# A change to a kernel

A Trainium2 kernel in raw Bass. Each change is traced through the code before it is run; then its result is given, and at the end why.

## The inputs

From the reference program:

~~~python
D_MODEL = 1024
BATCH = 1
SEQ = 128
DEPTH = 2
DEC_BATCH = 1
DEC_SEQ = 512
PAST_LEN = 128
GRID_W = 64
EPS = 1e-6
ROPE_BASE = 10000.0
Q_BLOCK = 128
N_BRANCH = 4
BRANCH_W = D_MODEL // 4
NA_HEADS = 4
NA_HEAD_DIM = 64
NA_KH = 8
NA_KW = 16
MLA_HEADS = 4
MLA_NOPE = 64
MLA_ROPE = 32
MLA_V = 64
MLA_Q_RANK = 384
MLA_KV_RANK = 256
DF_HEADS = 4
DF_HD = 32
DF_V = 64
SSM_HEADS = 4
SSM_P = 64
SSM_GROUPS = 2
SSM_N = 64
SSM_CONV = 3
SSM_CHUNK = 128
SSM_CONV_DIM = SSM_HEADS * SSM_P + 2 * SSM_GROUPS * SSM_N
N_EXPERTS = 16
EXPERT_FF = 1024
CAP_FACTOR = 2
IN_WIDTHS = (NA_HEADS * NA_HEAD_DIM, NA_HEADS * NA_HEAD_DIM, NA_HEADS * NA_HEAD_DIM,
             MLA_Q_RANK, MLA_KV_RANK, MLA_ROPE,
             DF_HEADS * 2 * DF_HD, DF_HEADS * 2 * DF_HD, DF_HEADS * DF_V,
             SSM_HEADS * SSM_P, SSM_HEADS * SSM_P, SSM_GROUPS * SSM_N, SSM_GROUPS * SSM_N, 2 * SSM_HEADS,
             N_BRANCH * D_MODEL)
IN_WIDTH = sum(IN_WIDTHS)
~~~

The reference program's inputs, by name, type and shape:

~~~text
x_prompt: float32 [1, 128, 1024]
x_sample: float32 [1, 512, 1024]
cache_na_k: float32 [1, 2, 128, 4, 64]
cache_na_v: float32 [1, 2, 128, 4, 64]
cache_mla_ckv: float32 [1, 2, 128, 256]
cache_mla_krope: float32 [1, 2, 128, 32]
cache_df_k: float32 [1, 2, 128, 4, 2, 32]
cache_df_v: float32 [1, 2, 128, 4, 64]
state_ssm: float32 [1, 2, 2, 4, 64, 64]
c: float32 [1, 1024]
c_ctx: float32 [1024]
mod_w: float32 [2, 1024, 6144]
mod_b: float32 [2, 6144]
norm1_g: float32 [2, 1024]
norm2_g: float32 [2, 1024]
w_in: float32 [2, 1024, 7080]
na_rel_bias: float32 [2, 4, 15, 31]
mla_q_norm_g: float32 [2, 384]
mla_kv_norm_g: float32 [2, 256]
mla_w_uq: float32 [2, 384, 384]
mla_w_ukv: float32 [2, 256, 512]
df_lambda: float32 [2, 4, 32]
df_subln_g: float32 [2, 64]
ssm_conv_w: float32 [2, 3, 512]
ssm_conv_b: float32 [2, 512]
ssm_dt_bias: float32 [2, 2, 4]
ssm_a_log: float32 [2, 2, 4]
ssm_d: float32 [2, 4]
ssm_norm_g: float32 [2, 256]
w_branch: float32 [2, 4, 256, 1024]
w_out: float32 [2, 1024, 1024]
router_w: float32 [2, 1024, 16]
exp_w_gate: float32 [2, 16, 1024, 1024]
exp_w_up: float32 [2, 16, 1024, 1024]
exp_w_down: float32 [2, 16, 1024, 1024]
final_norm_g: float32 [1024]
~~~

## The kernel

This version passes the check below. Parts that the changes do not touch are left out, as marked.

~~~python
import math
from contextlib import ExitStack, contextmanager
import numpy as np
# ... lines 4 to 9 stand in the diff
P = 128
D = 1024
KD = D // P
SAMPLE, PROMPT, CTX = 512, 128, 128
T = SAMPLE + PROMPT
NT = T // P
KEYS = SAMPLE + CTX + PROMPT
OWN_P = SAMPLE + CTX
# ... lines 18 to 22 left out
NE = 16
FF = 1024
CAP_S, CAP_P = 2 * SAMPLE // NE, 2 * PROMPT // NE
SLOTS = CAP_S + CAP_P
# ... lines 27 to 33 left out
GROUPS = ((0, 0, SAMPLE), (1, SAMPLE, T))
class Count:
    def __init__(self, sem):
        self.sem, self.n = sem, 0
    def mark(self, ins):
        self.n += 1
        ins.then_inc(self.sem, 1)
        return self.n
    def link(self, eng, ins):
        self.mark(ins)
        eng.wait_ge(self.sem, self.n)
class Load:
    def __init__(self, sem):
        self.sem, self.n = sem, 0
    def start(self, eng, out, in_):
        self.n += 1
        eng.dma_start(out, in_).then_inc(self.sem, 16)
# ... lines 51 to 54 left out
def stage(nc):
    with ExitStack() as own:
        sems = []
        def sem(name):
            s = own.enter_context(nc.semaphore(name))
            sems.append(s.num)
            return s
        def sb(name, shape, dt=F32):
            return own.enter_context(nc.sbuf_tensor(name, shape, dt))
        block = ExitStack()
        b = block.enter_context(nc.Block())
        yield b, sem, sb
        block.close()
        nc.all_engine_barrier(sems_to_clear=range(min(sems), max(sems) + 1))
def layer_row(ap, layer):
    names = " ".join(f"d{i}" for i in range(len(ap.shape) - 1))
    first, rest = ("d0", names.split(" ", 1)[1] if " " in names else "")
    return ap[bass.ds(layer, 1)].rearrange(f"l {names} -> (l {first}) {rest}".strip())
def chunk_columns(vec):
    return vec.rearrange("(c p) -> p c", p=P)
# ... lines 75 to 82 stand in the diff
V_END = V_LI + 2
FEATURE_CHUNKS = 20
M_V = FEATURE_CHUNKS * P
M_DT = M_V + 512
M_END = M_DT + 8
K_NA, K_DF, K_CKV, K_KR, K_N = 0, 2, 4, 6, 7
SXW = T + 4
SX_S, SX_P = 1, SAMPLE + 3
def pcol(t):
    return t * P if t < NT - 1 else SAMPLE + 2
def build(nc, io):
    with ExitStack() as whole:
        def sb(name, shape, dt=F32):
            return whole.enter_context(nc.sbuf_tensor(name, shape, dt))
        g = {}
        g["ps"] = whole.enter_context(nc.psum_tensor("ps", [P, 8, 512], F32))
        g["cst"] = sb("cst", [P, C_END])
        g["x"] = sb("x", [P, KD, T])
        g["h"] = sb("h", [P, KD, T])
        g["vec"] = sb("vec", [P, V_END])
        g["cond"] = sb("cond", [P, KD, 2])
        g["mod"] = sb("mod", [P, 48, 2])
# ... lines 105 to 110 stand in the diff
            norm(nc, g, "n1", g["gs1"], g["mod"][:, 0:8, :])
            with ExitStack() as mix:
                def mb(name, shape, dt=F32):
                    g[name] = mix.enter_context(nc.sbuf_tensor(name, shape, dt))
                mb("br", [P, 4, 2, T])
                with ExitStack() as heads:
                    def hb(name, shape, dt=F32):
                        g[name] = heads.enter_context(nc.sbuf_tensor(name, shape, dt))
# ... lines 119 to 124 left out
                    with ExitStack() as lat:
                        for name, shape in (("cq", [P, 3, T]), ("qn", [P, 2, T]), ("qr", [P, T]),
                                            ("kn", [P, 2, KEYS]), ("mv", [P, 6, 256])):
                            g[name] = lat.enter_context(nc.sbuf_tensor(name, shape, F32))
                        projections(nc, io, g, layer)
                        latent_heads(nc, io, g, layer)
                        attention(nc, io, g, layer)
                    ssm(nc, io, g, layer)
# ... lines 133 to 142 stand in the diff
        start_loads = Load(sem("start_loads"))
        @block.sync
        def _(sp):
            start_loads.start(sp, g["cst"][:], io["cst"])
            start_loads.start(sp, g["x"][:], io["x"])
            start_loads.start(sp, g["cond"][:], io["cond"])
            start_loads.start(sp, g["fin"][:], io["fin"])
            sp.wait_ge(start_loads.sem, start_loads.total)
def modulation(nc, io, g, layer):
    ps, vec, mod, cst = g["ps"], g["vec"], g["mod"], g["cst"]
    NCH, RING = 12, 4
    with stage(nc) as (block, sem, sb):
# ... lines 155 to 159 left out
        rows = sb("mod_rows", [2, NCH * 512])
# ... lines 161 to 164 left out
        src = layer_row(io["mod_w"], layer).rearrange("(k p) n -> p k n", p=P)
        @block.sync
        def _(sp):
            sp.dma_start(vec[:], layer_row(io["vec"], layer)).then_inc(vec_loaded, 16)
            for n in range(NCH):
                if n >= RING:
                    sp.wait_ge(chunk_done, n - RING + 1)
                sp.dma_start(w[:, n % RING], src[:, :, n * 512:(n + 1) * 512]).then_inc(w_loaded[n % RING], 16)
        @block.scalar
        def _(act):
            act.activation(e[:], g["cond"][:], ACT.Exp, scale=-1.0).then_inc(exp_done, 1)
        @block.tensor
        def _(pe):
# ... lines 178 to 195 left out
        def _(v):
# ... lines 197 to 200 left out
            for n in range(NCH):
                v.wait_ge(chunk_done, n + 1)
                v.tensor_copy(rows[:, n * 512:(n + 1) * 512], ps[0:2, n % 4, :]).then_inc(rows_done, 1)
# ... lines 204 to 211 left out
def norm(nc, g, name, gain, shift):
    ps, x, h, cst = g["ps"], g["x"], g["h"], g["cst"]
    with stage(nc) as (block, sem, sb):
# ... lines 215 to 222 left out
        def _(act):
# ... lines 224 to 239 left out
        def _(pe):
            for k in range(KD):
                pe.wait_ge(sq_ready, k + 1)
                pe.matmul(ps[:, 0, :], cst[:, C_ONE:C_ONE + P], sq[:, k % 2, 0:SAMPLE], start=(k == 0), stop=(k == KD - 1))
                pe.matmul(ps[:, 1, 0:PROMPT], cst[:, C_ONE:C_ONE + P], sq[:, k % 2, SAMPLE:T],
                          start=(k == 0), stop=(k == KD - 1)).then_inc(sq_used, 1)
        @block.vector
        def _(v):
            v.wait_ge(sq_used, KD)
            v.tensor_scalar(ms[:], ps[:, 0:2].rearrange("p a b -> p (a b)")[:, 0:T], 1.0 / D, EPS, ALU.mult, ALU.add).then_inc(ms_ready, 1)
            v.wait_ge(root_ready, 1)
            v.reciprocal(rstd[:], root[:]).then_inc(rstd_ready, 1)
            v.wait_ge(rstd_ready, 1)
            for k in range(KD):
                if k >= 2:
                    v.wait_ge(h_ready, k - 1)
                if shift is None:
                    v.scalar_tensor_tensor(out=xn[:, k % 2], in0=x[:, k], scalar=gain[:, k:k + 1], in1=rstd[:],
                                           op0=ALU.mult, op1=ALU.mult).then_inc(xn_ready, 1)
                else:
                    v.tensor_tensor(xn[:, k % 2], x[:, k], rstd[:], ALU.mult).then_inc(xn_ready, 1)
def projections(nc, io, g, layer):
    ps, h = g["ps"], g["h"]
# ... lines 263 to 274 left out
    with stage(nc) as (block, sem, sb):
# ... lines 276 to 280 left out
        src = layer_row(io["w_mix"], layer).rearrange("(k p) n -> p k n", p=P)
        ctx = Load(ctx_loaded)
        @block.sync
        def _(sp):
            for n in range(LOADS):
                if n >= RING:
                    sp.wait_ge(chunk_done, 4 * (n - RING + 1))
                sp.dma_start(w[:, n % RING], src[:, :, n * 512:(n + 1) * 512]).then_inc(w_loaded[n % RING], 16)
                if n == 0:
                    ctx.start(sp, kt[:, :, SAMPLE:OWN_P], layer_row(io["ctx_k"], layer))
                    ctx.start(sp, v_sb[:, 4, :], layer_row(io["ctx_v"], layer))
                    sp.dma_start(wdt[:], src[:, :, M_DT:M_END]).then_inc(dt_w_loaded, 16)
            sp.wait_ge(ctx_loaded, ctx.total)
        @block.tensor
        def _(pe):
# ... lines 296 to 321 left out
        def copy_out(eng, odd, copy, done):
            for i in range(FEATURE_CHUNKS + NT):
                if i % 2 != odd:
                    continue
                eng.wait_ge(chunk_done, i + 1)
# ... lines 327 to 337 left out
                last.then_inc(done, 1)
        @block.vector
        def _(v):
            copy_out(v, 0, v.tensor_copy, copied_v)
        @block.scalar
        def _(act):
            copy_out(act, 1, lambda o, i: act.activation(o, i, ACT.Copy), copied_a)
        @block.gpsimd
        def _(pool):
            pool.memset(sx[:, :, 0:1], 0.0)
            pool.memset(sx[:, :, SX_S + SAMPLE:SX_P], 0.0)
            pool.memset(sx[:, :, SXW - 1:SXW], 0.0).then_inc(pads, 1)
def latent_heads(nc, io, g, layer):
    ps, cst, vec, kt, qt, cq = g["ps"], g["cst"], g["vec"], g["kt"], g["qt"], g["cq"]
    qn, qr, kn, mv = g["qn"], g["qr"], g["kn"], g["mv"]
    SPLIT = ((0, SAMPLE, 0), (SAMPLE, T, OWN_P))
    def pair(b, n=T):
        return ps[:, b:b + 2].rearrange("p a b -> p (a b)")[:, 0:n]
    with stage(nc) as (block, sem, sb):
# ... lines 357 to 368 left out
        up_done, up_copied, turned, rotated = (
            sem(n) for n in ("up_done", "up_copied", "turned", "rotated"))
        units = []
        for c in range(3):
            dst = qn[:, c, :] if c < 2 else qr[:]
# ... lines 374 to 385 left out
        def _(sp):
            up.start(sp, wuq[:], layer_row(io["w_uq"], layer).rearrange("(k p) n -> p k n", p=P))
            up.start(sp, wukv[:], layer_row(io["w_ukv"], layer).rearrange("(k p) n -> p k n", p=P))
            sp.wait_ge(normed.sem, 1 + 3 + 4)
            sp.dma_start(layer_row(io["new_k"], layer), kt[:, :, OWN_P:KEYS]).then_inc(out_done, 16)
            sp.dma_start(layer_row(io["new_v"], layer), g["v"][:, 5, :]).then_inc(out_done, 16)
            sp.wait_ge(out_done, 32)
        @block.scalar
        def _(act):
            for c in range(3):
                act.activation(sq[:, c, :], cq[:, c, :], ACT.Square)
            for c in range(2):
                for a, z, ka in SPLIT:
                    last = act.activation(sq[:, 3 + c, a:z], kt[:, K_CKV + c, ka:ka + z - a], ACT.Square)
            last.then_inc(sq_ready, 1)
            act.wait_ge(ms_ready, 2)
            act.activation(root[:], ms[:], ACT.Sqrt).then_inc(root_ready, 1)
            for i in range(NU):
                act.wait_ge(up_done, i + 1)
                for dst, a, z in units[i][0]:
                    act.activation(dst, pair(2 * (i % 3), z), ACT.Copy).then_inc(up_copied, 1)
        @block.tensor
        def _(pe):
# ... lines 409 to 432 left out
        def _(v):
# ... lines 434 to 441 left out
            for c in range(2):
                for a, z, ka in SPLIT:
                    dst = kt[:, K_CKV + c, ka:ka + z - a]
# ... lines 445 to 454 left out
def attention(nc, io, g, layer):
    ps, cst, vec, kt, qt, br = g["ps"], g["cst"], g["vec"], g["kt"], g["qt"], g["br"]
    qn, qr, kn, mv, vv = g["qn"], g["qr"], g["kn"], g["mv"], g["v"]
    NA, MLA, DF = range(3)
    units = []
    for branch in (NA, MLA, DF):
        for hd in range(HEADS):
            lo, c = 64 * (hd % 2), hd // 2
            for t in range(NT):
                for comp in range(2 if branch == DF else 1):
# ... lines 465 to 474 left out
                    units.append(dict(branch=branch, hd=hd, t=t, comp=comp, parts=parts, vals=vals,
                                      scale=(64 ** -0.5, 96 ** -0.5, 32 ** -0.5)[branch],
                                      biased=branch == NA and t < NT - 1,
                                      first=comp == 0, last=branch != DF or comp == 1,
# ... lines 479 to 487 left out
    def out_place(u):
        x = units[u]
        lo = 64 * (x["hd"] % 2)
        return (br[lo:lo + 64, x["branch"], x["hd"] // 2, x["t"] * P:(x["t"] + 1) * P],
                ps[lo:lo + 64, 6 + outs[u] % 2, 0:P])
    with stage(nc) as (block, sem, sb):
# ... lines 494 to 516 left out
        chain = Count(sem("attention_vector_chain"))
        @block.sync
        def _(sp):
            sp.dma_start(bias[:], layer_row(io["bias"], layer)).then_inc(bias_loaded, 16)
        @block.tensor
        def _(pe):
            def score(u):
# ... lines 524 to 527 left out
                for a in range(k0, k1, 512):
                    z = min(a + 512, k1)
                    dst = scores(u, z - k0)[:, a - k0:z - k0]
# ... lines 531 to 593 left out
        def _(v):
# ... lines 595 to 605 left out
            def maximum(u):
# ... lines 607 to 612 left out
                if x["biased"]:
# ... lines 614 to 617 left out
                    chain.link(v, v.tensor_scalar(biased[:, u % 2, SAMPLE:n], src[:, SAMPLE:n], x["scale"], None, ALU.mult))
                    src = biased[:, u % 2, 0:n]
# ... lines 620 to 632 left out
            def copy_out(u):
                if units[u]["last"]:
                    v.wait_ge(out_done, u + 1)
                    dst, src = out_place(u)
# ... lines 637 to 651 left out
def ssm(nc, io, g, layer):
    ps, cst, vec, sx, sz, br = g["ps"], g["cst"], g["vec"], g["sx"], g["sz"], g["br"]
# ... lines 654 to 656 left out
    with stage(nc) as (block, sem, sb):
# ... lines 658 to 672 left out
        wd = sb("w_dif", [P, 4])
# ... lines 674 to 685 left out
        chain = Count(sem("ssm_vector_chain"))
# ... lines 687 to 689 left out
        def _(sp):
            sp.dma_start(state[:, 0], layer_row(io["state"], layer)).then_inc(state_loaded, 16)
            sp.wait_ge(y_added, 2 * NS)
            sp.dma_start(layer_row(io["new_state"], layer), state[:, 1]).then_inc(state_out, 16)
            sp.wait_ge(state_out, 16)
        @block.scalar
        def _(act):
# ... lines 697 to 721 left out
        def _(pe):
# ... lines 723 to 734 left out
            for t in range(NT):
                if t >= 1:
                    pe.wait_ge(bc_read, t)
                for gr in range(2):
                    lo = 64 * gr
# ... lines 740 to 743 left out
            for s, (dr, t) in enumerate(steps):
# ... lines 745 to 750 left out
                for hd in range(4):
                    lo, gl = 64 * (hd % 2), 64 * (hd // 2)
                    dst = ps[lo:lo + 64, 5 + 2 * (hd // 2), 0:P]
# ... lines 754 to 763 left out
        def _(v):
# ... lines 765 to 768 left out
            for c in range(4):
# ... lines 770 to 772 left out
                ins = v.scalar_tensor_tensor(out=xc[:, c], in0=sx[:, c, 2:2 + CW], scalar=w[2], in1=xc[:, c], op0=ALU.mult, op1=ALU.add)
# ... lines 774 to 778 left out
            v.tensor_scalar(dte[:], dte[:], 1.0, None, ALU.add).then_inc(dt_one, 1)
# ... lines 780 to 810 left out
            for s, (dr, t) in enumerate(steps):
# ... lines 812 to 814 left out
                v.tensor_copy(arep[:], a8[:, t, heads].unsqueeze(2).broadcast_to([P, 4, P])).then_inc(rep_ready, 1)
                v.wait_ge(dec_ready, 2 * s + 1)
                v.tensor_tensor(wd[:], along[:, :, lc], nac[:, t, heads], ALU.add).then_inc(wd_ready, 1)
# ... lines 818 to 824 left out
                for gr in range(2):
                    lo = 64 * gr
# ... lines 827 to 829 left out
                v.tensor_tensor(mm[:].rearrange("p (a b) c -> p a b c", a=2), dec[:].rearrange("p (a b) c -> p a b c", a=2),
                                gm[:, t, dr].unsqueeze(2).broadcast_to([P, 2, 2, P]), ALU.mult).then_inc(mix_ready, 1)
                v.wait_ge(y_done, s + 1)
                yt = y[:, :, t * P:(t + 1) * P]
                v.tensor_tensor(yt, yt, ps[:, 5:8:2, 0:P], ALU.add).then_inc(y_added, 1)
                for gr in range(2):
                    lo = 64 * gr
                    for m in range(2):
                        hd = 2 * gr + m
                        st = state[lo:lo + 64, t // 4, dr, m, :]
                        ins = v.scalar_tensor_tensor(out=st, in0=st, scalar=e0[lo:lo + 64, hd, lc:lc + 1],
# ... lines 841 to 848 left out
            v.tensor_scalar(yms[:], ps[:, 0:2].rearrange("p a b -> p (a b)")[:, 0:T], 1.0 / 256, EPS, ALU.mult, ALU.add).then_inc(yms_ready, 1)
# ... lines 850 to 854 left out
def merge(nc, io, g, layer):
    ps, x, h, br, mod = g["ps"], g["x"], g["h"], g["br"], g["mod"]
# ... lines 857 to 860 left out
    def pair(b):
        return ps[:, b:b + 2].rearrange("p a b -> p (a b)")[:, 0:T]
    with stage(nc) as (block, sem, sb):
        w = sb("merge_w", [P, RING, KD, 512])
        wb = sb("merge_wb", [P, 2, 2, D])
        eg = sb("gate_exp", [P, 2, T])
# ... lines 867 to 870 left out
        gate_done, proj_done, exp_done, gated, out_done, x_added = (
            sem("merge_" + n) for n in ("gate_done", "proj_done", "exp_done", "gated", "out_done", "x_added"))
        chain = Count(sem("merge_vector_chain"))
# ... lines 874 to 877 left out
        def _(sp):
            for i in range(10):
                if i >= RING:
                    sp.wait_ge(proj_done, 4 * (i - RING + 1))
                src = w_gate[:, :, i * 512:(i + 1) * 512] if i < 8 else w_out[:, :, (i - 8) * 512:(i - 7) * 512]
                sp.dma_start(w[:, i % RING], src).then_inc(w_loaded[i % RING], 16)
                if i < 8 and i % 2 == 0:
                    n = i // 2
                    if n >= 2:
                        sp.wait_ge(proj_done, 8 * (n - 1))
                    sp.dma_start(wb[:, n % 2], w_branch[n]).then_inc(wb_loaded[n % 2], 16)
        @block.tensor
        def _(pe):
            for u, (n, d) in enumerate(units):
# ... lines 892 to 902 left out
                last.then_inc(gate_done, 1)
# ... lines 904 to 912 left out
            for d in range(KD):
# ... lines 914 to 916 left out
                if d >= 4:
                    pe.wait_ge(x_added, d - 3)
# ... lines 919 to 924 left out
        def _(act):
            for u in range(NU):
                act.wait_ge(gate_done, u + 1)
                if u >= 2:
                    act.wait_ge(gated, u - 1)
                act.activation(eg[:, u % 2], pair(2 * (u % 2)), ACT.Exp, scale=-1.0).then_inc(exp_done, 1)
        @block.vector
        def _(v):
            for u, (n, d) in enumerate(units):
# ... lines 934 to 937 left out
                dst = mix[:, d] if n == 0 else prod[:, u % 2]
                v.tensor_tensor(dst, pair(4 + 2 * (u % 2)), eg[:, u % 2], ALU.mult).then_inc(gated, 1)
# ... lines 940 to 943 left out
            for d in range(KD):
# ... lines 945 to 948 left out
                last.then_inc(x_added, 1)
def router(nc, io, g, layer):
    ps, cst, h, htok, pos, aff = g["ps"], g["cst"], g["h"], g["htok"], g["pos"], g["aff"]
    with stage(nc) as (block, sem, sb):
# ... lines 953 to 963 left out
        rw_loaded, logits_done, tok_turned, tok_copied, arg_ready, exp_done, aff_ready, aff_turned, slot_ready, slot_turned = (
            sem("router_" + n) for n in ("w_loaded", "logits_done", "tok_turned", "tok_copied", "arg_ready", "exp_done",
                                         "aff_ready", "aff_turned", "slot_ready", "slot_turned"))
        chain = Count(sem("router_vector_chain"))
        @block.sync
        def _(sp):
            sp.dma_start(rw[:], layer_row(io["router_w"], layer).rearrange("(k p) n -> p k n", p=P)).then_inc(rw_loaded, 16)
        @block.tensor
        def _(pe):
# ... lines 973 to 978 left out
            for t in range(NT):
# ... lines 980 to 984 left out
                last.then_inc(tok_turned, 1)
# ... lines 986 to 994 left out
        def _(act):
            act.wait_ge(arg_ready, 1)
            act.activation(e[:], e[:], ACT.Exp).then_inc(exp_done, 1)
            for t in range(NT):
                act.wait_ge(tok_turned, t + 1)
                act.activation(htok[:, t, :], ps[:, 2 * (t % 2):2 * (t % 2) + 2].rearrange("p a b -> p (a b)"),
                               ACT.Copy).then_inc(tok_copied, 1)
        @block.vector
# ... lines 1003 to 1010 stand in the diff
            v.tensor_tensor(e[:], logits, mx[:].unsqueeze(2).broadcast_to([P, NT, NE]), ALU.subtract).then_inc(arg_ready, 1)
            v.wait_ge(exp_done, 1)
            link(v.tensor_reduce(su[:], e[:], AXX, ALU.add))
            link(v.reciprocal(rc[:], su[:]))
            v.tensor_tensor(aff[:, :, 0:NE], e[:], rc[:].unsqueeze(2).broadcast_to([P, NT, NE]), ALU.mult).then_inc(aff_ready, 1)
            v.wait_ge(aff_turned, 1)
            link(v.tensor_copy(left[:], ps[0:NE, 4:6].rearrange("p a b -> p (a b)")[:, 0:T]))
# ... lines 1018 to 1025 left out
            v.tensor_scalar(slot[:], slot[:], -1.0, None, ALU.add).then_inc(slot_ready, 1)
            v.wait_ge(slot_turned, 1)
            chain.mark(v.tensor_copy(pos[:, :, 0:NE], ps[:, 7, 0:NT * NE].rearrange("p (a b) -> p a b", a=NT)))
class LoopCount:
    def __init__(self, sem, i, per, base=0):
        self.sem, self.i, self.per, self.base, self.n = sem, i, per, base, 0
    def mark(self, ins):
        self.n += 1
        ins.then_inc(self.sem, 1)
# ... lines 1035 to 1177 stand in the diff
        y_out = sem("y_out")
        @block.sync
        def _(sp):
            sp.dma_start(io["y"], g["h"][:]).then_inc(y_out, 16)
            sp.wait_ge(y_out, 16)
def constants():
    c = np.zeros((P, C_END), np.float32)
    i, j = np.arange(P)[:, None], np.arange(P)[None, :]
# ... lines 1186 to 1193 left out
    start = np.clip(col - 8, 0, GRID_W - 16)
    c[:, C_WIN:C_WIN + GRID_W] = np.where((kc >= start) & (kc < start + 16), 0.0, -1e30)
    quarter = ROPE // 4
    inv = (10000.0 ** (-np.arange(quarter, dtype=np.float32) / quarter)).astype(np.float32)
    f = (np.arange(P) % ROPE) // 2
    tok = np.arange(SAMPLE)
    at = np.where(f[:, None] < quarter, (tok // GRID_W)[None, :], (tok % GRID_W)[None, :]).astype(np.float32)
# ... lines 1201 to 1206 stand in the diff
    def feat(x, chunks):
        return x.reshape(x.shape[0], chunks, P).transpose(2, 1, 0)
    def cols(x):
        return x.reshape(L, -1, P).transpose(0, 2, 1)
    def everywhere(x):
        x = x.reshape(L, 1, -1)
        return np.broadcast_to(x, (L, P, x.shape[2]))
# ... lines 1214 to 1219 left out
    o["vec"] = np.concatenate([
        cols(a["mod_b"]), cols(a["norm1_g"]), cols(a["norm2_g"]), cols(a["mla_q_norm_g"]), cols(a["mla_kv_norm_g"]),
        np.tile(a["df_subln_g"], (1, 2))[:, :, None], cw, cols(a["ssm_conv_b"]), everywhere(a["ssm_dt_bias"]),
# ... lines 1223 to 1234 left out
    rows = []
# ... lines 1236 to 1253 left out
def collect(r):
# ... lines 1255 to 1260 left out
    return (y[None, SAMPLE:], y[None, :SAMPLE], keys(K_NA, 2).reshape(1, L, PROMPT, HEADS, 64),
            nv[:, :, :256].reshape(1, L, PROMPT, HEADS, 64), keys(K_CKV, 2), keys(K_KR, 1)[..., :ROPE],
            keys(K_DF, 2).reshape(1, L, PROMPT, HEADS, 2, 32), nv[:, :, 256:].reshape(1, L, PROMPT, HEADS, 64), state)
def kernel(**inputs):
    import concourse.bacc as bacc
    from concourse.bass_utils import run_bass_kernel_spmd
    arrays = lay_out({n: np.asarray(v) for n, v in inputs.items()})
    nc = bacc.Bacc("TRN2", target_bir_lowering=False, num_devices=1)
# ... lines 1269 to 1274 stand in the diff
~~~

## The check

Each version is built for the chip and then run in the instruction-level simulator with its race detector on. The run must end, and the outputs must be finite and agree with the reference within bounds. A version can fail by a data race, a semaphore race, a deadlock, NaN or inf, wrong values, a read of memory that it has not written, or a refusal by the build. The simulator fills memory that was never written with NaN and refuses most reads of bytes that still belong to an earlier tile.

## Change 1, to the kernel above

~~~diff
--- before.py
+++ after.py
@@ -4,6 +4,7 @@
 import concourse.bass as bass
 from concourse import mybir
 F32 = mybir.dt.float32
+F32R = mybir.dt.float32r
 ALU = mybir.AluOpType
 ACT = mybir.ActivationFunctionType
 AXX = mybir.AxisListType.X
@@ -75,8 +76,8 @@
 C_ID, C_LE, C_GE, C_ROT, C_BLK, C_ONE, C_SLOT, C_WIN = 0, 128, 256, 384, 512, 640, 768, 768 + SLOTS
 C_COS = C_WIN + GRID_W
 C_SIN = C_COS + SAMPLE
-C_LAM = C_SIN + SAMPLE
-C_END = C_LAM + 1
+C_TOK = C_SIN + SAMPLE
+C_END = C_TOK + NT
 V_MODB, V_N1, V_N2, V_QG, V_KVG, V_SUB, V_CW, V_CB, V_DTB, V_ALOG, V_SD, V_SG, V_LAM = (
     0, 48, 56, 64, 67, 69, 70, 82, 86, 94, 102, 104, 106)
 V_LI = V_LAM + 128
@@ -105,6 +106,8 @@
         g["gs1"] = sb("gs1", [P, KD, 2])
         g["gs2"] = sb("gs2", [P, KD, 2])
         g["fin"] = sb("fin", [P, KD])
+        g["xe_loaded"] = [whole.enter_context(nc.semaphore(f"xe_loaded{i}")) for i in range(2)]
+        g["rows_added"] = whole.enter_context(nc.semaphore("rows_added"))
         begin(nc, io, g)
         with nc.Fori(0, DEPTH) as layer:
             modulation(nc, io, g, layer)
@@ -133,10 +136,15 @@
                 merge(nc, io, g, layer)
             norm(nc, g, "n2", g["gs2"], g["mod"][:, 24:32, :])
             with ExitStack() as moe:
-                for name, shape in (("htok", [P, NT, D]), ("pos", [P, NT, NE + 1]), ("aff", [P, NT, NE + 1])):
-                    g[name] = moe.enter_context(nc.sbuf_tensor(name, shape, F32))
-                router(nc, io, g, layer)
+                for name, shape, dt in (("rows", [SLOTS, NE], mybir.dt.uint32), ("weight", [SLOTS, NE], F32)):
+                    g[name] = moe.enter_context(nc.sbuf_tensor(name, shape, dt))
+                with ExitStack() as route:
+                    for name, shape in (("htok", [P, NT, D]), ("pos", [P, NT, NE]), ("aff", [P, NT, NE])):
+                        g[name] = route.enter_context(nc.sbuf_tensor(name, shape, F32))
+                    router(nc, io, g, layer)
+                    choose(nc, io, g)
                 experts(nc, io, g, layer)
+            add_experts(nc, io, g)
         finish(nc, io, g)
 def begin(nc, io, g):
     with stage(nc) as (block, sem, sb):
@@ -1003,8 +1011,6 @@
         def _(v):
             link = lambda ins: chain.link(v, ins)
             logits = ps[:, 6, 0:NT * NE].rearrange("p (a b) -> p a b", a=NT)
-            chain.mark(v.memset(pos[:, :, NE:NE + 1], -1.0))
-            chain.mark(v.memset(aff[:, :, NE:NE + 1], 0.0))
             chain.mark(v.memset(ones[:], 1.0))
             v.wait_ge(logits_done, 1)
             link(v.tensor_reduce(mx[:], logits, AXX, ALU.max))
@@ -1035,143 +1041,246 @@
     def link(self, eng, ins):
         self.mark(ins)
         eng.wait_ge(self.sem, self.i * self.per + (self.base + self.n))
-def experts(nc, io, g, layer):
-    ps, cst, x, acc, htok, pos, aff, mod = (g[n] for n in ("ps", "cst", "x", "h", "htok", "pos", "aff", "mod"))
-    def pair(b, rows, n):
-        return ps[0:rows, b:b + 2].rearrange("p a b -> p (a b)")[:, 0:n]
+def choose(nc, io, g):
+    ps, cst, htok, pos, aff = g["ps"], g["cst"], g["htok"], g["pos"], g["aff"]
+    rows, weight = g["rows"], g["weight"]
     with stage(nc) as (block, sem, sb):
-        wg = sb("exp_wg", [P, KD, FF])
-        wu = sb("exp_wu", [P, KD, FF])
-        wd = sb("exp_wd", [P, KD, D])
-        pc = sb("pos_col", [P, NT])
-        fc = sb("aff_col", [P, NT])
-        pick = sb("pick", [P, NT, SLOTS])
-        give = sb("give", [P, NT, SLOTS])
-        give_t = sb("give_turned", [SLOTS, T])
-        xe = sb("xe", [SLOTS, D])
-        xet = sb("xe_turned", [P, KD, SLOTS])
-        hid = sb("hid", [SLOTS, FF])
-        hidt = sb("hid_turned", [P, KD, SLOTS])
-        ye = sb("ye", [SLOTS, D])
-        wg_loaded, wu_loaded, wd_loaded = sem("wg_loaded"), sem("wu_loaded"), sem("wd_loaded")
-        (picks_ready, gathered, gives_turned, xe_copied, give_copied, xe_turned, xet_copied, gate_done, up_done, gate_exp,
-         hid_ready, hid_turned, hidt_copied, down_done, ye_copied, chunk_scattered, chunk_added) = (
-            sem("exp_" + n) for n in (
-                "picks_ready", "gathered", "gives_turned", "xe_copied", "give_copied", "xe_turned", "xet_copied", "gate_done",
-                "up_done", "gate_exp", "hid_ready", "hid_turned", "hidt_copied", "down_done", "ye_copied", "chunk_scattered",
-                "chunk_added"))
-        chain_sem = sem("exp_vector_chain")
-        def expert_w(name, e):
-            a = io[name][bass.ds(layer, 1), bass.ds(e, 1)] if not isinstance(e, int) else io[name][bass.ds(layer, 1), e:e + 1]
-            return a.rearrange("l e (k p) n -> p (l e k) n", p=P)
+        info = sb("tok_info", [P, NT, NE, 2])
+        pick = sb("pick", [P, 2, NT, SLOTS])
+        zero = sb("zero_rows", [P, D])
+        zero_ready, info_ready, pick_ready, picked, slots_done, rows_out = (
+            sem("choose_" + n) for n in ("zero_ready", "info_ready", "pick_ready", "picked", "slots_done", "rows_out"))
+        @block.gpsimd
+        def _(pool):
+            pool.memset(zero[:], 0.0).then_inc(zero_ready, 1)
         @block.sync
         def _(sp):
-            def load(e, first):
-                for buf, name, used, loaded in ((wg, "exp_w_gate", gate_done, wg_loaded), (wu, "exp_w_up", up_done, wu_loaded),
-                                                (wd, "exp_w_down", down_done, wd_loaded)):
-                    if not first:
-                        sp.wait_ge(used, e)
-                    sp.dma_start(buf[:], expert_w(name, e)).then_inc(loaded, 16)
-            load(0, True)
-            with sp.Fori(1, NE) as e:
-                load(e, False)
+            sp.dma_start(io["tok_rows"].rearrange("(t p) d -> p t d", p=P), htok[:]).then_inc(rows_out, 16)
+            sp.wait_ge(zero_ready, 1)
+            for t in range(NT):
+                sp.dma_start(io["sum_rows"][t * P:(t + 1) * P, :], zero[:]).then_inc(rows_out, 16)
+            sp.wait_ge(rows_out, 16 * (NT + 1))
+        @block.vector
+        def _(v):
+            v.tensor_copy(info[:, :, :, 0], cst[:, C_TOK:C_TOK + NT].unsqueeze(2).broadcast_to([P, NT, NE]))
+            v.tensor_copy(info[:, :, :, 1], aff[:, :, 0:NE]).then_inc(info_ready, 1)
+            for e in range(NE):
+                if e >= 2:
+                    v.wait_ge(picked, e - 1)
+                v.tensor_tensor(pick[:, e % 2], cst[:, C_SLOT:C_SLOT + SLOTS].unsqueeze(1).broadcast_to([P, NT, SLOTS]),
+                                pos[:, :, e:e + 1].broadcast_to([P, NT, SLOTS]), ALU.is_equal).then_inc(pick_ready, 1)
+            v.wait_ge(picked, NE)
+            found = ps[0:SLOTS, 0, 0:2 * NE].rearrange("p (a b) -> p a b", b=2)
+            v.tensor_copy(rows[:], found[:, :, 0])
+            v.tensor_copy(weight[:], found[:, :, 1]).then_inc(slots_done, 1)
         @block.tensor
         def _(pe):
-            with pe.Fori(0, NE) as e:
-                pe.wait_ge(picks_ready, e + 1)
-                for half in range(2):
-                    for t in range(NT):
-                        last = pe.matmul(ps[0:SLOTS, half, :], pick[:, t, :], htok[:, t, half * 512:(half + 1) * 512],
-                                         start=(t == 0), stop=(t == NT - 1))
-                last.then_inc(gathered, 1)
+            pe.wait_ge(info_ready, 1)
+            for e in range(NE):
+                pe.wait_ge(pick_ready, e + 1)
                 for t in range(NT):
-                    last = pe.transpose(ps[0:SLOTS, 2 + t // 4, (t % 4) * P:(t % 4 + 1) * P], give[:, t, :], cst[:, C_ID:C_ID + P])
-                last.then_inc(gives_turned, 1)
-                pe.wait_ge(xe_copied, e + 1)
+                    last = pe.matmul(ps[0:SLOTS, 0, 2 * e:2 * e + 2], pick[:, e % 2, t, :], info[:, t, e, :],
+                                     start=(t == 0), stop=(t == NT - 1))
+                last.then_inc(picked, 1)
+def experts(nc, io, g, layer):
+    ps, cst, rows, weight = (g[n] for n in ("ps", "cst", "rows", "weight"))
+    UNITS, RAW, SPLIT = 6, 4, 2
+    WEIGHTS = ("exp_w_gate", "exp_w_up", "exp_w_down")
+    def pair(b, rows_, n):
+        return ps[0:rows_, b:b + 2].rearrange("p a b -> p (a b)")[:, 0:n]
+    def turned(b):
+        return ps[:, b:b + 2, 0:4 * SLOTS]
+    with stage(nc) as (block, sem, sb):
+        raw = sb("w_raw", [P, RAW, KD, 512])
+        whi = sb("w_hi", [P, SPLIT, KD, 512], F32R)
+        wlo = sb("w_lo", [P, SPLIT, KD, 512], F32R)
+        xe = sb("xe", [SLOTS, 2, D])
+        xhi = sb("xe_hi", [P, KD, SLOTS], F32R)
+        xlo = sb("xe_lo", [P, KD, SLOTS], F32R)
+        hid = sb("hid", [SLOTS, FF])
+        hhi = sb("hid_hi", [P, KD, SLOTS], F32R)
+        hlo = sb("hid_lo", [P, KD, SLOTS], F32R)
+        ye = sb("ye", [SLOTS, 2, D])
+        raw_loaded = [sem(f"raw_loaded{i}") for i in range(RAW)]
+        xe_loaded, rows_added = g["xe_loaded"], g["rows_added"]
+        (split_free, hi_ready, lo_ready, xe_turned, xhi_ready, xlo_ready, gate_exp, hid_ready,
+         hid_turned, hhi_ready, hlo_ready, ye_free, ye_ready, down_free) = (
+            sem("exp_" + n) for n in (
+                "split_free", "hi_ready", "lo_ready", "xe_turned", "xhi_ready", "xlo_ready",
+                "gate_exp", "hid_ready", "hid_turned", "hhi_ready", "hlo_ready", "ye_free", "ye_ready", "down_free"))
+        chain_sem = sem("exp_vector_chain")
+        def each_pair(eng, body):
+            with eng.Fori(0, NE // 2 - 1) as q:
+                for j in range(2):
+                    body(q * 2 + j, q, j, False)
+            for j in range(2):
+                body(NE - 2 + j, NE // 2 - 1, j, j == 1)
+        @block.sync
+        def _(sp):
+            def load(e, j, u):
+                i = UNITS * j + u
+                src = io[WEIGHTS[u // 2]][bass.ds(layer, 1), bass.ds(e, 1)] if not isinstance(e, int) else \
+                    io[WEIGHTS[u // 2]][bass.ds(layer, 1), e:e + 1]
+                half = slice((u % 2) * 512, (u % 2 + 1) * 512)
+                sp.dma_start(raw[:, i % RAW], src.rearrange("l e (k p) n -> p (l e k) n", p=P)[:, :, half]).then_inc(
+                    raw_loaded[i % RAW], 16)
+            def expert(e, q, j, last_one):
+                for u in range(UNITS - RAW if last_one else UNITS):
+                    sp.wait_ge(lo_ready, e * UNITS + (u + 1))
+                    ahead = u + RAW
+                    load(e + ahead // UNITS, (j + ahead // UNITS) % 2, ahead % UNITS)
+            for u in range(RAW):
+                load(0, 0, u)
+            each_pair(sp, expert)
+        @block.gpsimd
+        def _(pool):
+            def gather(e):
+                pool.indirect_dma_start(out=xe[:, e % 2, :], out_offset=None, in_=io["tok_rows"],
+                                        in_offset=bass.IndirectOffsetOnAxis(rows[:, e:e + 1], 0)).then_inc(xe_loaded[e % 2], 16)
+            pool.sem_inc(ye_free, 2)
+            gather(0)
+            gather(1)
+            for e in range(NE):
+                if e + 2 < NE:
+                    pool.wait_ge(xe_turned, e + 1)
+                    gather(e + 2)
+                pool.wait_ge(ye_ready, e + 1)
+                pool.indirect_dma_start(out=io["sum_rows"], out_offset=bass.IndirectOffsetOnAxis(rows[:, e:e + 1], 0),
+                                        in_=ye[:, e % 2, :], in_offset=None, compute_op=ALU.add).then_inc(rows_added, 16)
+                pool.wait_ge(rows_added, layer * (16 * NE) + 16 * (e + 1))
+                pool.sem_inc(ye_free, 1)
+        @block.tensor
+        def _(pe):
+            def turn_tokens(e, q, j):
+                pe.wait_ge(xe_loaded[j], layer * (8 * NE) + (q * 16 + 16))
                 for k in range(KD):
-                    last = pe.transpose(ps[:, k // 4, (k % 4) * SLOTS:(k % 4 + 1) * SLOTS], xe[:, k * P:(k + 1) * P],
+                    last = pe.transpose(ps[:, 4 + k // 4, (k % 4) * SLOTS:(k % 4 + 1) * SLOTS], xe[:, j, k * P:(k + 1) * P],
                                         cst[0:SLOTS, C_ID:C_ID + SLOTS])
                 last.then_inc(xe_turned, 1)
-                pe.wait_ge(xet_copied, e + 1)
-                for w, loaded, done, b in ((wg, wg_loaded, gate_done, 4), (wu, wu_loaded, up_done, 6)):
-                    pe.wait_ge(loaded, 16 * e + 16)
-                    for half in range(2):
-                        for k in range(KD):
-                            last = pe.matmul(ps[0:SLOTS, b + half, :], xet[:, k, :], w[:, k, half * 512:(half + 1) * 512],
-                                             start=(k == 0), stop=(k == KD - 1))
-                    last.then_inc(done, 1)
+            def unit(e, j, u, bank, hi, lo):
+                s = (UNITS * j + u) % SPLIT
+                pe.wait_ge(lo_ready, e * UNITS + (u + 1))
+                for k in range(KD):
+                    pe.matmul(ps[0:SLOTS, bank, :], hi[:, k, :], whi[:, s, k, :], start=(k == 0), stop=False)
+                    pe.matmul(ps[0:SLOTS, bank, :], hi[:, k, :], wlo[:, s, k, :], start=False, stop=False)
+                    last = pe.matmul(ps[0:SLOTS, bank, :], lo[:, k, :], whi[:, s, k, :], start=False, stop=(k == KD - 1))
+                last.then_inc(split_free, 1)
+            def expert(e, q, j, last_one):
+                pe.wait_ge(xlo_ready, e + 1)
+                for u in range(4):
+                    unit(e, j, u, u, xhi, xlo)
+                if not last_one:
+                    turn_tokens(e + 1, q + 1 if j else q, 1 - j)
                 pe.wait_ge(hid_ready, e + 1)
+                pe.wait_ge(down_free, e + 1)
                 for k in range(KD):
-                    last = pe.transpose(ps[:, k // 4, (k % 4) * SLOTS:(k % 4 + 1) * SLOTS], hid[:, k * P:(k + 1) * P],
+                    last = pe.transpose(ps[:, 6 + k // 4, (k % 4) * SLOTS:(k % 4 + 1) * SLOTS], hid[:, k * P:(k + 1) * P],
                                         cst[0:SLOTS, C_ID:C_ID + SLOTS])
                 last.then_inc(hid_turned, 1)
-                pe.wait_ge(hidt_copied, e + 1)
-                pe.wait_ge(give_copied, e + 1)
-                pe.wait_ge(wd_loaded, 16 * e + 16)
-                for half in range(2):
-                    for k in range(KD):
-                        last = pe.matmul(ps[0:SLOTS, 2 + half, :], hidt[:, k, :], wd[:, k, half * 512:(half + 1) * 512],
-                                         start=(k == 0), stop=(k == KD - 1))
-                last.then_inc(down_done, 1)
-                pe.wait_ge(ye_copied, e + 1)
-                for k in range(KD):
-                    if k >= 2:
-                        pe.wait_ge(chunk_added, e * KD + (k - 1))
-                    b = 4 + 2 * (k % 2)
-                    pe.matmul(ps[:, b, :], ye[:, k * P:(k + 1) * P], give_t[:, 0:SAMPLE], start=True, stop=True)
-                    pe.matmul(ps[:, b + 1, 0:PROMPT], ye[:, k * P:(k + 1) * P], give_t[:, SAMPLE:T],
-                              start=True, stop=True).then_inc(chunk_scattered, 1)
-                pe.wait_ge(chunk_added, e * KD + KD)
+                pe.wait_ge(hlo_ready, e + 1)
+                for u in (4, 5):
+                    unit(e, j, u, 2 + u, hhi, hlo)
+            pe.sem_inc(split_free, SPLIT)
+            turn_tokens(0, 0, 0)
+            each_pair(pe, expert)
         @block.scalar
         def _(act):
-            with act.Fori(0, NE) as e:
-                act.wait_ge(gathered, e + 1)
-                act.activation(xe[:], pair(0, SLOTS, D), ACT.Copy).then_inc(xe_copied, 1)
-                act.wait_ge(gives_turned, e + 1)
-                act.activation(give_t[:], pair(2, SLOTS, T), ACT.Copy).then_inc(give_copied, 1)
-                act.wait_ge(gate_done, e + 1)
-                act.activation(hid[:], pair(4, SLOTS, FF), ACT.Exp, scale=-1.0).then_inc(gate_exp, 1)
-                act.wait_ge(down_done, e + 1)
-                act.activation(ye[:], pair(2, SLOTS, D), ACT.Copy).then_inc(ye_copied, 1)
+            def split_hi(e, q, j, u):
+                if u == UNITS:
+                    e, q, j, u = e + 1, q + j, 1 - j, 0
+                i = UNITS * j + u
+                act.wait_ge(raw_loaded[i % RAW], q * (16 * 2 * UNITS // RAW) + 16 * (i // RAW + 1))
+                act.wait_ge(split_free, e * UNITS + (u + 1))
+                act.activation(whi[:, i % SPLIT], raw[:, i % RAW], ACT.Copy).then_inc(hi_ready, 1)
+            def tokens_hi(e):
+                act.wait_ge(xe_turned, e + 1)
+                act.activation(xhi[:].rearrange("p (a b) c -> p a (b c)", a=2), turned(4), ACT.Copy).then_inc(xhi_ready, 1)
+            def expert(e, q, j, last_one):
+                for u in (1, 2, 3):
+                    split_hi(e, q, j, u)
+                act.wait_ge(split_free, e * UNITS + (SPLIT + 2))
+                act.activation(hid[:], pair(0, SLOTS, FF), ACT.Exp, scale=-1.0).then_inc(gate_exp, 1)
+                split_hi(e, q, j, 4)
+                split_hi(e, q, j, 5)
+                act.wait_ge(hid_turned, e + 1)
+                act.activation(hhi[:].rearrange("p (a b) c -> p a (b c)", a=2), turned(6), ACT.Copy).then_inc(hhi_ready, 1)
+                if not last_one:
+                    tokens_hi(e + 1)
+                    split_hi(e, q, j, UNITS)
+                act.wait_ge(split_free, e * UNITS + (SPLIT + UNITS))
+                act.wait_ge(ye_free, e + 1)
+                act.activation(ye[:, j, :], pair(6, SLOTS, D), ACT.Copy, scale=weight[:, bass.ds(e, 1)] if not isinstance(e, int)
+                               else weight[:, e:e + 1]).then_inc(ye_ready, 1)
+                act.sem_inc(down_free, 1)
+            act.sem_inc(down_free, 1)
+            tokens_hi(0)
+            split_hi(0, 0, 0, 0)
+            each_pair(act, expert)
         @block.vector
         def _(v):
-            def picks(e, chain):
-                if isinstance(e, int):
-                    pcol_, acol = pos[:, :, e:e + 1], aff[:, :, e:e + 1]
-                else:
-                    pcol_, acol = pos[:, :, bass.ds(e, 1)], aff[:, :, bass.ds(e, 1)]
-                chain.mark(v.tensor_copy(pc[:].unsqueeze(2), pcol_))
-                chain.link(v, v.tensor_copy(fc[:].unsqueeze(2), acol))
-                chain.link(v, v.tensor_tensor(pick[:], cst[:, C_SLOT:C_SLOT + SLOTS].unsqueeze(1).broadcast_to([P, NT, SLOTS]),
-                                              pc[:].unsqueeze(2).broadcast_to([P, NT, SLOTS]), ALU.is_equal))
-                v.tensor_tensor(give[:], pick[:], fc[:].unsqueeze(2).broadcast_to([P, NT, SLOTS]), ALU.mult).then_inc(picks_ready, 1)
-            start = LoopCount(chain_sem, 0, 0)
-            start.mark(v.memset(acc[:], 0.0))
-            picks(0, start)
-            with v.Fori(0, NE) as e:
-                chain = LoopCount(chain_sem, e, 6, base=start.n)
-                v.wait_ge(xe_turned, e + 1)
-                v.tensor_copy(xet[:].rearrange("p (a b) c -> p a (b c)", a=2), ps[:, 0:2, 0:4 * SLOTS]).then_inc(xet_copied, 1)
-                v.wait_ge(gives_turned, e + 1)
-                picks(e + 1, chain)
+            def split_lo(e, j, u):
+                if u == UNITS:
+                    e, j, u = e + 1, 1 - j, 0
+                i = UNITS * j + u
+                v.wait_ge(hi_ready, e * UNITS + (u + 1))
+                v.tensor_tensor(wlo[:, i % SPLIT], raw[:, i % RAW], whi[:, i % SPLIT].bitcast(F32), ALU.subtract).then_inc(lo_ready, 1)
+            def tokens_lo(e):
+                v.wait_ge(xhi_ready, e + 1)
+                v.tensor_tensor(xlo[:].rearrange("p (a b) c -> p a (b c)", a=2), turned(4),
+                                xhi[:].bitcast(F32).rearrange("p (a b) c -> p a (b c)", a=2), ALU.subtract).then_inc(xlo_ready, 1)
+            def expert(e, q, j, last_one):
+                chain = LoopCount(chain_sem, e, 3)
+                for u in (1, 2, 3):
+                    split_lo(e, j, u)
                 v.wait_ge(gate_exp, e + 1)
                 chain.link(v, v.tensor_scalar(hid[:], hid[:], 1.0, None, ALU.add))
                 chain.link(v, v.reciprocal(hid[:], hid[:]))
-                chain.link(v, v.tensor_tensor(hid[:], hid[:], pair(4, SLOTS, FF), ALU.mult))
-                v.wait_ge(up_done, e + 1)
-                v.tensor_tensor(hid[:], hid[:], pair(6, SLOTS, FF), ALU.mult).then_inc(hid_ready, 1)
-                v.wait_ge(hid_turned, e + 1)
-                v.tensor_copy(hidt[:].rearrange("p (a b) c -> p a (b c)", a=2), ps[:, 0:2, 0:4 * SLOTS]).then_inc(hidt_copied, 1)
+                chain.link(v, v.tensor_tensor(hid[:], hid[:], pair(0, SLOTS, FF), ALU.mult))
+                split_lo(e, j, 4)
+                v.wait_ge(split_free, e * UNITS + (SPLIT + 4))
+                v.tensor_tensor(hid[:], hid[:], pair(2, SLOTS, FF), ALU.mult).then_inc(hid_ready, 1)
+                v.wait_ge(hhi_ready, e + 1)
+                v.tensor_tensor(hlo[:].rearrange("p (a b) c -> p a (b c)", a=2), turned(6),
+                                hhi[:].bitcast(F32).rearrange("p (a b) c -> p a (b c)", a=2), ALU.subtract).then_inc(hlo_ready, 1)
+                if not last_one:
+                    tokens_lo(e + 1)
+                split_lo(e, j, 5)
+                if not last_one:
+                    split_lo(e, j, UNITS)
+                assert chain.n == chain.per
+            tokens_lo(0)
+            split_lo(0, 0, 0)
+            each_pair(v, expert)
+def add_experts(nc, io, g):
+    ps, cst, x, mod = g["ps"], g["cst"], g["x"], g["mod"]
+    with stage(nc) as (block, sem, sb):
+        tok = sb("sum_tok", [P, NT, D])
+        loaded = [sem(f"sum_loaded{t}") for t in range(NT)]
+        tok_turned, x_added = sem("sum_turned"), sem("sum_added")
+        @block.sync
+        def _(sp):
+            for t in range(NT):
+                sp.dma_start(tok[:, t, :], io["sum_rows"][t * P:(t + 1) * P, :]).then_inc(loaded[t], 16)
+        @block.tensor
+        def _(pe):
+            for t in range(NT):
+                pe.wait_ge(loaded[t], 16)
+                if t >= 4:
+                    pe.wait_ge(x_added, t - 3)
                 for k in range(KD):
-                    v.wait_ge(chunk_scattered, e * KD + (k + 1))
-                    v.tensor_tensor(acc[:, k, :], acc[:, k, :], pair(4 + 2 * (k % 2), P, T), ALU.add).then_inc(chunk_added, 1)
-                assert chain.n == chain.per
-            v.wait_ge(chunk_added, KD * NE)
-            for k in range(KD):
-                for grp, a, z in GROUPS:
-                    last = v.scalar_tensor_tensor(out=x[:, k, a:z], in0=acc[:, k, a:z], scalar=mod[:, 40 + k, grp:grp + 1],
-                                                  in1=x[:, k, a:z], op0=ALU.mult, op1=ALU.add)
-            last.then_inc(chain_sem, 1)
+                    last = pe.transpose(ps[:, 2 * (t % 4) + k // 4, (k % 4) * P:(k % 4 + 1) * P],
+                                        tok[:, t, k * P:(k + 1) * P], cst[:, C_ID:C_ID + P])
+                last.then_inc(tok_turned, 1)
+        @block.vector
+        def _(v):
+            for t in range(NT):
+                grp = int(t == NT - 1)
+                v.wait_ge(tok_turned, t + 1)
+                for k in range(KD):
+                    dst = x[:, k, t * P:(t + 1) * P]
+                    last = v.scalar_tensor_tensor(out=dst, in0=ps[:, 2 * (t % 4) + k // 4, (k % 4) * P:(k % 4 + 1) * P],
+                                                  scalar=mod[:, 40 + k, grp:grp + 1], in1=dst, op0=ALU.mult, op1=ALU.add)
+                last.then_inc(x_added, 1)
 def finish(nc, io, g):
     norm(nc, g, "nf", g["fin"], None)
     with stage(nc) as (block, sem, sb):
@@ -1201,6 +1310,7 @@
     angle = at * inv[f % quarter][:, None]
     c[:, C_COS:C_COS + SAMPLE] = np.cos(angle)
     c[:, C_SIN:C_SIN + SAMPLE] = np.sin(angle)
+    c[:, C_TOK:C_TOK + NT] = np.arange(NT)[None, :] * P + np.arange(P)[:, None]
     return c
 def lay_out(a):
     L = DEPTH
@@ -1269,6 +1379,8 @@
     io = {n: nc.dram_tensor(f"in_{n}", a.shape, mybir.dt.from_np(a.dtype), kind="ExternalInput").ap() for n, a in arrays.items()}
     for n, shape in OUTS.items():
         io[n] = nc.dram_tensor(f"out_{n}", shape, F32, kind="ExternalOutput").ap()
+    for n in ("tok_rows", "sum_rows"):
+        io[n] = nc.dram_tensor(n, (T, D), F32).ap()
     build(nc, io)
     r = run_bass_kernel_spmd(nc, [{f"in_{n}": a for n, a in arrays.items()}], core_ids=[0])
     return tuple(np.ascontiguousarray(v) for v in collect(r.results[0]))
~~~

### Trace

1. Hunks in order.
- `F32R` dtype name added.
- `C_LAM` (one column) becomes `C_TOK` (NT = 5 columns); `C_END` = 1941.
- `xe_loaded[0..1]` and `rows_added` are allocated for the whole kernel.
- `rows`, `weight` [80,16] span the experts; `htok`, `pos`, `aff` sit in an inner scope, the last two now NE wide; `choose` and `add_experts` are called.
- The router loses two memsets of column NE.
- `choose` is new: PSUM bank 0, DRAM `tok_rows` and `sum_rows`.
- `experts` is rewritten: gather, hi/lo split, scatter-add; banks 0-7.
- `add_experts` is new.
- `constants` fills `C_TOK`; `kernel` creates two DRAM tensors.

2. Names. Does anything still use `C_LAM` or column NE? `constants` as printed sets `C_SIN` and then returns, with no `C_LAM`. The unseen parts cannot be searched. `choose` indexes e = 0..15, so column NE is not read in printed code. The router writes `pos[:, :, 0:NE]` and `aff[:, :, 0:NE]`, the full new width.

3. Space in `experts`, bytes per partition.
- Stage: `raw` 65536, `whi` and `wlo` 32768 each, `xe` 8192, `xhi` and `xlo` 2560 each, `hid` 4096, `hhi` and `hlo` 2560 each, `ye` 8192. Sum 161792.
- Standing: `cst` 7764, `x` and `h` 20480 each, `vec` 944, `cond` 64, `mod` 384, `gs1`, `gs2` 64 each, `fin` 32. Sum 50276.
- `rows`, `weight`: 128.

The total is 212196. The Trainium skill's SBUF page gives about 208 KiB usable, about 212,800 bytes, which leaves about 600. Rounding a few tensors to 32 bytes costs tens of bytes. It fits, narrowly; any further reserve by the builder is not shown.

4. `choose` ordering. `pick` has two slots: e=2 waits `picked` ≥ 1, e=15 waits 14, so each slot is free before rewriting. PE waits `info_ready`, then `pick_ready` e+1. All 16 groups share bank 0, each with `start=(t == 0)`. Does a later start destroy earlier columns? The Trainium skill's PSUM page says `first_mm` clears bits, not data. Groups run one after another, so finished columns stay. Vector reads bank 0 after `picked` ≥ 16.

`rows` carries no increment, but `weight` follows it on Vector and the stage ends in a barrier. The SP queue waits `rows_out` ≥ 96 for six DMAs, and `zero_ready` before storing `zero`. Thus both DRAM tensors are fully written before the gather.

5. Indices. Each slot holds a token number up to 639, a sum with one nonzero term, converted to uint32. The capacities are 64+16 = 80 = SLOTS. How `left` selects tokens is partly omitted, but the old gather used the same `pos`. Tokens within one expert are distinct, so a scatter-add does not repeat a row.

6. Gather ring. `gather(0)` and `gather(1)` use different semaphores. At e=0 Pool waits `xe_turned` ≥ 1 and gathers 2 into slot 0, whose transposes are complete. PE's thresholds in layer 0: expert 0 at 16 on sem 0; expert 1 at 16 on sem 1; expert 2 (q+1 = 1) at 32 on sem 0; expert 15 at 7*16+16 = 128 on sem 1. Layer 1 adds `8 * NE` = 128, exactly the eight gathers per semaphore. Could stage clearing wipe these? They are allocated before every stage semaphore and held throughout, so the range from the smallest to the largest stage number should lie apart; the allocator is not shown.

7. Scatter. `rows_added` reaches 256 per layer, matching `layer * (16 * NE)`. Pool waits after each scatter, so no two accumulates overlap. `ye_free` starts at 2; after scatter 0 it is 3, and expert 2 waits 3. The `sem_inc` follows a wait on the DMA, so it stands for completion.

8. Raw ring. A pair has 12 units, 3 per raw slot, hence 48 per q. Unit 0 waits 16, unit 4 (slot 0) 32, unit 8 48; q=1 starts at 64. SP reloads after `lo_ready` for the unit four earlier, when both Scalar and Vector have read it. Expert 14 loads 15's units 0-3 at u=2..5; expert 15 loads only units 4 and 5. All 96 units appear.

9. Split ring. Global unit n waits `split_free` ≥ n+1. With the initial 2, that means n-1 units done, including n-2, the slot's last user. `split_lo` follows `hi_ready` n+1, and PE waits `lo_ready` n+1. At `u == UNITS` the tuple uses the old j: (e+1, q+j, 1-j, 0), right for both parities.

10. Deadlock, expert 0. Scalar converts unit 0, then 1; unit 2 needs PE's unit 0, which has `lo_ready` 1 and `xlo_ready` 1. Unit 3 needs unit 1. Exp waits `split_free` 4, units 0 and 1 done. Vector's second product waits 6, all four done. PE turns expert 1's tokens, then waits `hid_ready`. Scalar's units 4 and 5 need only units 2 and 3. After `hid_turned`, `hhi_ready` and `hlo_ready`, PE runs unit 4, with `lo_ready` 5 already issued before `hid_ready`. Scalar's unit 6 needs unit 4; unit 5 needs Vector's `split_lo` 5, whose hi is done. Scalar then waits 8, all six units. Pool issues `gather(e+2)` before waiting `ye_ready`, so PE's next token turn is fed. No cycle; the int tail keeps the same order and drops only next-expert steps.

11. PSUM. Banks 0-1 are overwritten in expert e+1 after `xlo_ready` e+2, and Vector issues that after both hid products. Banks 2-3 follow the same event. Banks 4-5 are rewritten after PE's wait on the prior `xlo_ready`. In banks 6-7 Scalar reads for `hhi`, Vector waits `hhi_ready`, and PE waits `hlo_ready`.

`act.sem_inc(down_free, 1)` trails the `ye` activation. The Trainium skill's PSUM page warns that a sequencer increment may fire before the engine instruction finishes. Is bank 6 then overwritten early? PE also waits `hid_ready` of the next expert, which needs its `gate_exp`, attached to a later activation on strictly FIFO Scalar. `pe.wait_ge(hid_ready, e + 1)` therefore closes the gap even if `down_free` is early.

12. Tile reuse. `xhi` is rewritten after `xe_turned` e+2, behind PE's units 0-3. `hid` is rewritten after `hid_turned`. `hhi` is rewritten after `split_free` covered units 4 and 5. `chain` makes three marks per expert, equal to `per`.

13. Operands. Each Vector subtract has at most one PSUM input. Matmul pairs are F32R on both sides, from tiles written as F32R; hi·hi, hi·lo and lo·hi retain most fp32 precision. The `Copy` with a `[80,1]` scale is a per-partition scale operand; its register-held column is new, and the Trainium skill does not say whether the builder objects.

14. `add_experts`. Tiles 0..3 use bank pairs 0-1 to 6-7; tile 4 waits `x_added` ≥ 1. Each load has its own semaphore. Token tile 4 takes group 1, the prompt. All loads finish before the stage ends, so layer 1's zeroing is ordered after them.

15. No fault follows from the printed lines. The riskiest new access is the reuse of banks 6-7, closed by the `hid_ready` wait. Remaining risks are the margin of about 600 bytes and the builder's view of the dynamic scale. The forecast is a pass.

Verdict before the run: it passes the check (chance of passing: 77 in 100).

### Result

The version passed the check.

## Why change 1 passed

A near version failed with a semaphore race:

~~~text
SemaphoreRace: Pool (I-7900) drains, which waits for semaphore $226 xe_loaded0 to reach 256, the software DGE's count for the DMAs it queued on it, but the semaphore is at 128 after being decremented or cleared without a dma_reset: on hardware Pool is still waiting (dma_reset the semaphore before clearing it).
~~~

From that version to this one:

~~~diff
--- before.py
+++ after.py
@@ -107,4 +107,6 @@
         g["gs2"] = sb("gs2", [P, KD, 2])
         g["fin"] = sb("fin", [P, KD])
+        g["xe_loaded"] = [whole.enter_context(nc.semaphore(f"xe_loaded{i}")) for i in range(2)]
+        g["rows_added"] = whole.enter_context(nc.semaphore("rows_added"))
         begin(nc, io, g)
         with nc.Fori(0, DEPTH) as layer:
@@ -1101,11 +1103,10 @@
         ye = sb("ye", [SLOTS, 2, D])
         raw_loaded = [sem(f"raw_loaded{i}") for i in range(RAW)]
-        xe_loaded = [sem(f"xe_loaded{i}") for i in range(2)]
+        xe_loaded, rows_added = g["xe_loaded"], g["rows_added"]
         (split_free, hi_ready, lo_ready, xe_turned, xhi_ready, xlo_ready, gate_exp, hid_ready,
-         hid_turned, hhi_ready, hlo_ready, ye_free, ye_ready, down_free, rows_added) = (
+         hid_turned, hhi_ready, hlo_ready, ye_free, ye_ready, down_free) = (
             sem("exp_" + n) for n in (
                 "split_free", "hi_ready", "lo_ready", "xe_turned", "xhi_ready", "xlo_ready",
-                "gate_exp", "hid_ready", "hid_turned", "hhi_ready", "hlo_ready", "ye_free", "ye_ready", "down_free",
-                "rows_added"))
+                "gate_exp", "hid_ready", "hid_turned", "hhi_ready", "hlo_ready", "ye_free", "ye_ready", "down_free"))
         chain_sem = sem("exp_vector_chain")
         def each_pair(eng, body):
@@ -1147,10 +1148,10 @@
                 pool.indirect_dma_start(out=io["sum_rows"], out_offset=bass.IndirectOffsetOnAxis(rows[:, e:e + 1], 0),
                                         in_=ye[:, e % 2, :], in_offset=None, compute_op=ALU.add).then_inc(rows_added, 16)
-                pool.wait_ge(rows_added, 16 * (e + 1))
+                pool.wait_ge(rows_added, layer * (16 * NE) + 16 * (e + 1))
                 pool.sem_inc(ye_free, 1)
         @block.tensor
         def _(pe):
             def turn_tokens(e, q, j):
-                pe.wait_ge(xe_loaded[j], q * 16 + 16)
+                pe.wait_ge(xe_loaded[j], layer * (8 * NE) + (q * 16 + 16))
                 for k in range(KD):
                     last = pe.transpose(ps[:, 4 + k // 4, (k % 4) * SLOTS:(k % 4 + 1) * SLOTS], xe[:, j, k * P:(k + 1) * P],
~~~

The risky place is the three completion semaphores (two `xe_loaded`, one `rows_added`) that Pool's indirect DMAs raise inside a stage that runs twice. `stage` ends with `nc.all_engine_barrier(sems_to_clear=...)`, which clears every semaphore made by its own `sem`.

The near version made `xe_loaded` and `rows_added` that way. Each `xe_loaded` slot takes eight gathers per layer, 8 × 16 = 128. After the second layer's gathers the software DGE had counted 256 on `xe_loaded0`, while the semaphore, cleared after layer 0, stood at 128. That is the message: Pool "drains, which waits for semaphore $226 xe_loaded0 to reach 256". The rule, that this count survives a clear without a `dma_reset`, comes from the message.

Here both names come from `whole.enter_context(nc.semaphore(...))`, outside any stage, so `sems` never holds them and they keep counting. Uncleared semaphores need thresholds that grow: `layer * (8 * NE)` adds 128 and `layer * (16 * NE)` adds 256. Without those terms the layer 1 waits would pass on layer 0's increments (not run). The near `rows_added` would likely meet the same fault at 512 against 256; the message names only `xe_loaded0`. The message says hardware would still be waiting; no chip run shows it.

The trace in hindsight. The forecast was right. Steps 6 and 7 decided it: the semaphores are allocated outside the stages and held, and the layer terms 128 and 256 equal what eight gathers per semaphore and sixteen scatters add. Step 6 saw that clearing could wipe them, but both steps missed the reason they must not be cleared, Pool's own running count for queued DMAs. Step 6 rested on the unprinted allocator for the clear range; step 3 on an unprinted reserve beyond its margin of about 600 bytes; step 13 on the builder's view of the register-held scale column. The pass settles all three for the build and simulator. Step 5 leaned on left-out router lines, which the value check bears out.

To carry over. When Pool-issued DMAs signal a semaphore inside a stage that repeats and clears its semaphores, check whether that semaphore is cleared without a `dma_reset`. If it is held across iterations instead, check that every wait adds the increments of earlier iterations.
